# A change to a kernel

A Trainium2 kernel in raw Bass. Each change is traced through the code before it is run; then its result is given, and at the end why.

## The inputs

From the reference program:

~~~python
D_MODEL = 1024
BATCH = 1
SEQ = 1024
DEPTH = 2
GRID_W = 64
CTX_LEN = 256
HEAD_DIM = 64
BLOCK = 128
EPS = 1e-6
ROPE_BASE = 10000.0
DIFF_HEADS = 4
DIFF_V = 2 * HEAD_DIM
SWA_Q_HEADS = 8
SWA_KV_HEADS = 2
SWA_GROUP = SWA_Q_HEADS // SWA_KV_HEADS
WINDOW = 128
MLA_HEADS = 8
MLA_Q_LORA = 512
MLA_KV_LORA = 256
MLA_NOPE = 64
MLA_ROPE = 32
MLA_QK = MLA_NOPE + MLA_ROPE
MLA_V = 64
NA_HEADS = 8
NA_ROWS_MAX = 8
NA_COLS = 16
D_FF = 4 * D_MODEL
N_EVEN = (DEPTH + 1) // 2
N_ODD = DEPTH // 2
EVEN_SPLITS = (DIFF_HEADS * 2 * HEAD_DIM, DIFF_HEADS * 2 * HEAD_DIM, DIFF_HEADS * DIFF_V,
               SWA_Q_HEADS * HEAD_DIM, SWA_KV_HEADS * HEAD_DIM, SWA_KV_HEADS * HEAD_DIM)
ODD_SPLITS = (MLA_Q_LORA, MLA_KV_LORA, MLA_ROPE,
              NA_HEADS * HEAD_DIM, NA_HEADS * HEAD_DIM, NA_HEADS * HEAD_DIM)
EVEN_IN = sum(EVEN_SPLITS)
ODD_IN = sum(ODD_SPLITS)
MIX_OUT = DIFF_HEADS * DIFF_V + SWA_Q_HEADS * HEAD_DIM
kernel_name = 'hybrid_diffusion_prefix_trunk'
~~~

The reference program's inputs, by name, type and shape:

~~~text
x: float32 [1, 1024, 1024]
c: float32 [1, 1024]
ctx: float32 [1, 256, 1024]
c_ctx: float32 [1024]
ada_w: float32 [2, 1024, 6144]
ada_b: float32 [2, 6144]
norm1_g: float32 [2, 1024]
norm2_g: float32 [2, 1024]
w_out: float32 [2, 1024, 1024]
mlp_w1: float32 [2, 1024, 4096]
mlp_w2: float32 [2, 4096, 1024]
ev_w_in: float32 [1, 1024, 2304]
diff_q_g: float32 [1, 64]
diff_k_g: float32 [1, 64]
diff_lam: float32 [1, 4, 64]
diff_subln_g: float32 [1, 128]
swa_q_g: float32 [1, 64]
swa_k_g: float32 [1, 64]
swa_sink: float32 [1, 8]
od_w_in: float32 [1, 1024, 2336]
mla_qa_g: float32 [1, 512]
mla_kva_g: float32 [1, 256]
mla_wq_up: float32 [1, 512, 768]
mla_wkv_up: float32 [1, 256, 1024]
mla_q_g: float32 [1, 96]
mla_k_g: float32 [1, 96]
na_q_g: float32 [1, 64]
na_k_g: float32 [1, 64]
na_rpb: float32 [1, 8, 15, 31]
~~~

## The kernel

This version passes the check below. Parts that the changes do not touch are left out, as marked.

~~~python
from collections import namedtuple
from contextlib import ExitStack, contextmanager
import math
import numpy as np
import concourse.bass as bass
from concourse import mybir
ALU = mybir.AluOpType
ACT = mybir.ActivationFunctionType
AX = mybir.AxisListType
F32 = mybir.dt.float32
F32R = mybir.dt.float32r
P = 128
D_MODEL = 1024
KT = D_MODEL // P
SEQ = 1024
CTX = 256
TOK = SEQ + CTX
NT = TOK // P
LT = SEQ // P
GRID_W = 64
HD = 64
EPS = 1e-6
MASKED = -2.0 ** 100
DIFF_HEADS = 4
LAM_INIT = 0.8 - 0.6 * math.exp(0.0)
# ... lines 26 to 31 stand in the diff
RPB_R, RPB_C = 2 * NA_ROWS - 1, 2 * NA_COLS - 1
PADW = 2 * GRID_W - 1
def f32(ap):
    return ap.bitcast(F32)
class Phases:
    def __init__(self, nc):
        self.nc, self.before = nc, None
    @contextmanager
    def phase(self, name, sems):
        st = ExitStack()
        s = namedtuple("Semaphores", sems)(*[st.enter_context(self.nc.semaphore(f"{name}_{n}")) for n in sems.split()])
        yield s
        if self.before is not None:
            self.before[0].close()
        self.before = (st, s)
    def clear_before(self, sp):
        if self.before is not None:
            for sem in self.before[1]:
                sp.sem_clear(sem)
    def end(self):
        with self.nc.Block() as block:
            @block.sync
            def _(sp):
# ... lines 55 to 60 left out
def shape_constants():
    out = {}
    def rope(rot):
        t = np.arange(SEQ, dtype=np.int32)
        row, col = (t // GRID_W).astype(np.float32), (t % GRID_W).astype(np.float32)
# ... lines 66 to 79 left out
    before, after = np.where(c >= q, 0, MASKED), np.where(c <= q, 0, MASKED)
# ... lines 81 to 86 left out
    out["cmaskT"] = np.tile(col.T, (2, 2))
    first, last = np.zeros((2, P, P), np.float32)
# ... lines 89 to 93 left out
class Core:
    def __init__(self, nc, st, ins, out):
        self.nc, self.ins, self.out = nc, ins, out
        self.phases = Phases(nc)
        def sb(name, shape, dt=F32):
            return st.enter_context(nc.sbuf_tensor(name, shape, dt))
# ... lines 100 to 104 left out
        self.ones = sb("ones_sb", [P, P])
        self.identr = sb("identr_sb", [P, P], F32R)
        self.onesr = sb("onesr_sb", [P, P], F32R)
        self.eps = sb("eps_sb", [P, 1])
        self.ps = st.enter_context(nc.psum_tensor("ps", [P, 8, 512], F32))
# ... lines 110 to 121 left out
        self.bias = dram("rpb_bias", [GRID_W, NA_HEADS * RPB_R, GRID_W])
        self.biasT = dram("rpb_biasT", [GRID_W, RPB_R + 1, NA_HEADS, GRID_W])
def opening(k):
# ... lines 125 to 127 left out
    with k.phases.phase("open", names) as s, ExitStack() as st:
        def sb(name, shape, dt=F32):
            return st.enter_context(nc.sbuf_tensor(name, shape, dt))
        HALF = D_MODEL // 2
        HF = HALF // P
        N_HALVES = 6 * D_MODEL // HALF
        XB, WB = 4, 3
        rows = sb("rows", [48, P])
# ... lines 136 to 147 left out
        TB, CB, AB = 0, 4, 6
# ... lines 149 to 153 left out
        with nc.Block() as block:
            @block.sync
            def _(sp):
# ... lines 157 to 174 left out
            def _(pe):
# ... lines 176 to 221 left out
            def _(act):
# ... lines 223 to 254 left out
            def _(dve):
# ... lines 256 to 284 left out
                def modulation(n):
                    j, f0 = n // 2, (n % 2) * HF
                    dve.wait_ge(s.colT, n + 1)
                    part = k.ps[:, CB + n % 2, 0:2 * HF].rearrange("p (f a) -> p f a", a=2)
# ... lines 289 to 320 left out
def project(k, name, layer, w_in, col0, n_cols, units, keeps_h, sums_at=None):
# ... lines 322 to 334 left out
    RAW, LAG, MB, TB = 6, 2, 4, 4
    v_width = max(u.v for u in units)
# ... lines 337 to 341 left out
    with k.phases.phase(name, names) as s, ExitStack() as st:
        def sb(nm, shape, dt=F32):
            return st.enter_context(nc.sbuf_tensor(f"{name}_{nm}", shape, dt))
        wh, wl = sb("wh", [P, KT, n_cols], F32R), sb("wl", [P, KT, n_cols], F32R)
        raw = sb("wraw", [P, RAW, 512])
# ... lines 347 to 363 left out
        with nc.Block() as block:
            @block.sync
            def _(sp):
# ... lines 367 to 415 left out
            def _(pe):
# ... lines 417 to 438 left out
                def turn(n):
                    u, x = units[jobs[n][1]], nth_head[n]
                    pe.wait_ge(s.lo, x + 1)
                    if x >= 2:
                        pe.wait_ge(s.tc, x - 1)
                    for g in range(u.heads):
                        mm = pe.matmul(k.ps[:, TB + 2 * (x % 2) + g // 4, (g % 4) * P:(g % 4 + 1) * P],
                                       qh[:, x % 2, g].rearrange("p a d -> p (a d)"), k.identr[:], start=True, stop=True)
                    mm.then_inc(s.tr, 1)
# ... lines 448 to 454 left out
            def _(act):
                def modulate(t, tiles):
# ... lines 457 to 459 left out
                    for f in tiles:
                        a = nc.scalar.activation(h[:, f], h[:, f], ACT.Identity, scale=k.mods[:, layer, 1, f, w:w + 1],
                                                 bias=k.mods[:, layer, 0, f, w:w + 1])
# ... lines 463 to 489 left out
                def values(n):
                    u, x = units[jobs[n][1]], nth_value[n]
                    act.wait_ge(s.mm, n + 1)
                    if x >= 2:
                        act.wait_ge(vd[x % 2], 16 * (x // 2))
                    nc.scalar.copy(vst[:, x % 2, 0:u.v], k.ps[:, n % MB, u.heads * HD:u.heads * HD + u.v]).then_inc(s.vc, 1)
# ... lines 496 to 539 left out
                def low_part(n):
                    H, x = units[jobs[n][1]].heads, nth_head[n]
                    dve.wait_ge(s.hi, x + 1)
                    nc.vector.tensor_tensor(qh[:, x % 2, 0:H, 1], y[:, x % 2, 0:H * HD].rearrange("p (h d) -> p h d", d=HD),
                                            f32(qh[:, x % 2, 0:H, 0]), ALU.subtract).then_inc(s.lo, 1)
# ... lines 545 to 607 left out
            def _(pool):
# ... lines 609 to 643 left out
        self.heads_gain, self.gain_scale, self.base, self.values = heads_gain, gain_scale, base, values
        self.width, self.up = rank + extra, w_up.shape[1]
def project_low_rank(k, name, layer, w_in, q, kv):
    nc = k.nc
    H, D, R = MLA_HEADS, MLA_QK, MLA_ROPE
# ... lines 649 to 656 left out
    RT = [x.rank // P for x in ranks]
# ... lines 658 to 660 left out
    RAW, LAG = 3, 2
    IB, LB, UB, TB = (0, 7), 1, 3, 5
    names = ("gains scaled ropec hl0 hl1 wr0 wr1 wr2 whi wlo mm sql rl rli low ah alo at atc up kr kq kb ka ku kc rk kx vc "
             "sqd red y root ri yn w u yf hi lo tr tc qd0 qd1 qd2 qd3 vd")
    with k.phases.phase(name, names) as s, ExitStack() as st:
        def sb(nm, shape, dt=F32):
            return st.enter_context(nc.sbuf_tensor(f"{name}_{nm}", shape, dt))
# ... lines 668 to 671 left out
        raw = sb("raw", [P, RAW, 1024])
# ... lines 673 to 695 left out
        with nc.Block() as block:
            @block.sync
            def _(sp):
# ... lines 699 to 742 left out
            def _(pe):
# ... lines 744 to 807 left out
            def _(act):
# ... lines 809 to 833 left out
                def stage_low(n):
# ... lines 835 to 837 left out
                    rt = RT[jobs[n][1]]
# ... lines 839 to 852 left out
                def roots(n):
                    act.wait_ge(s.red, n + 1)
                    bias = k.eps[:]
                    if n in nth_value:
                        v = nth_value[n]
                        act.wait_ge(s.kb, v + 1)
                        bias = kbias[:, v % 2:v % 2 + 1]
# ... lines 860 to 895 left out
            def _(dve):
                def cut(x):
                    r, f, up = slices[x]
                    dve.wait_ge(s.whi, x + 1)
                    hi, lo = (uh[r][:, f], ul[r][:, f]) if up else (wh[r][:, f], wl[r][:, f])
# ... lines 901 to 916 left out
                def low_part(n):
                    dve.wait_ge(s.hi, n + 1)
                    nc.vector.tensor_tensor(qh[:, n % 2, :, 1], y[:], f32(qh[:, n % 2, :, 0]), ALU.subtract).then_inc(s.lo, 1)
                def heads(n):
                    (t, r), me = jobs[n], n + 1
                    values = n in nth_value
# ... lines 923 to 947 left out
                    for b in range(2):
                        nc.vector.tensor_tensor(v5(u_[:])[:, :, :, b], v5(rot)[:, :, :, 1 - b],
                                                sin[:, :, :, b].broadcast_to([P, H, 2, R // 4]), ALU.mult).then_inc(s.u, 1)
                    dve.wait_ge(s.u, 2 * x + 2)
                    nc.vector.tensor_tensor(rot, rot, rope[:, 0, t].unsqueeze(1).broadcast_to([P, H, R]), ALU.mult).then_inc(s.w, 1)
                    dve.wait_ge(s.w, x + 1)
                    nc.vector.tensor_tensor(rot, rot, u_[:], ALU.add).then_inc(s.yf, 1)
# ... lines 955 to 971 left out
            def _(pool):
# ... lines 973 to 975 left out
                for n in value_jobs:
# ... lines 977 to 980 left out
                        pool.wait_ge(s.rk, v)
                    nc.gpsimd.tensor_tensor(a, kr[:, v % 2], gain[1][:, MLA_NOPE:D], ALU.mult).then_inc(s.ka, 1)
                    pool.wait_ge(s.ka, v + 1)
                    for b in range(2):
                        nc.gpsimd.tensor_tensor(v4(u)[:, :, b], v4(a)[:, :, 1 - b], v4(rope[:, 1, t])[:, :, b], ALU.mult).then_inc(s.ku, 1)
                    pool.wait_ge(s.ku, 2 * v + 2)
                    nc.gpsimd.tensor_tensor(a, a, rope[:, 0, t], ALU.mult).then_inc(s.kc, 1)
                    pool.wait_ge(s.kc, v + 1)
                    if v:
                        pool.wait_ge(s.kx, v)
                    nc.gpsimd.tensor_tensor(done, a, u, ALU.add).then_inc(s.rk, 1)
class BiasSpread:
    NAMES = "zero rows rowsR wide wideR turned bias"
    HR = NA_HEADS * RPB_R
    def __init__(self, k, rpb):
        self.k, self.rpb = k, rpb
    def tiles(self, sb):
        self.rows, self.rowsR = sb("pad_rows", [self.HR, PADW + 1]), sb("pad_rowsR", [self.HR, PADW + 1])
        self.wide = sb("pad_wide", [self.HR, GRID_W * (PADW + 1)])
# ... lines 1000 to 1017 stand in the diff
        sp.dma_start(self.rows[:, mid:mid + RPB_C], self.rpb.rearrange("h r c -> (h r) c")).then_inc(s.rows, 16)
        for r in range(RPB_R):
            at = (RPB_R - 1 - r) * NA_HEADS
            sp.dma_start(self.rowsR[at:at + NA_HEADS, mid:mid + RPB_C], self.rpb[:, r]).then_inc(s.rowsR, 16)
        sp.wait_ge(s.wide, 1)
        sp.dma_start(self.k.bias.rearrange("c r k -> r c k"), self.falling()).then_inc(s.bias, 16)
    def last_store(self, s, sp):
        sp.wait_ge(s.turned, 1)
        sp.dma_start(self.k.biasT[:, 0:RPB_R].rearrange("k r h c -> (r h) k c"), self.turned[:]).then_inc(s.bias, 16)
class Piece:
    def __init__(self, q, runs, masks=(), bias=None):
        self.q, self.masks, self.bias = q, masks, bias
        self.tiles, self.mm, col = [], [], 0
        for key, n in runs:
            for c in range(0, n, P):
                self.tiles.append(((key + c) // P, min(P, n - c)))
            while n:
                m = min(n, 512 - col % 512)
                if self.mm and self.mm[-1][0] + self.mm[-1][2] == col and self.mm[-1][1] + self.mm[-1][2] == key and col % 512:
                    self.mm[-1] = (self.mm[-1][0], self.mm[-1][1], self.mm[-1][2] + m)
                else:
                    self.mm.append((col, key, m))
                col, key, n = col + m, key + m, n - m
        self.width = col
def window_pieces():
    out = []
    for q in range(LT):
        lo, hi = max(0, q - 1), min(LT, q + 2)
# ... lines 1046 to 1048 left out
def neighbour_pieces():
    out = []
    for q in range(LT):
        rows = [min(max(r - NA_ROWS // 2, 0), 2 * LT - NA_ROWS) for r in (2 * q, 2 * q + 1)]
        n = rows[1] - rows[0] + NA_ROWS
        n += n % 2
        out.append(Piece(q, [(SEQ, CTX), (rows[0] * GRID_W, n * GRID_W)],
                         bias=(rows[0] - 2 * q + NA_ROWS - 1, n, rows[1] > rows[0])))
# ... lines 1057 to 1063 left out
class Step:
    def __init__(self, block, key, q, n, first, last):
        self.block, self.key, self.q, self.n, self.first, self.last = block, key, q, n, first, last
def steps_of_head(pieces):
    seen = [[t for t, _ in u.tiles] for u in pieces]
    out, blocks = [], []
    for b, q0 in enumerate(range(0, len(pieces), 4)):
        tiles = range(q0, min(q0 + 4, len(pieces)))
        blocks.append((q0, len(tiles)))
        for key in [LT] + list(range(LT)) + list(range(LT + 1, NT)):
            qs = [q for q in tiles if key in seen[q]]
            if qs:
                assert qs == list(range(qs[0], qs[-1] + 1))
                out.append(Step(b, key, qs[0], len(qs), key == LT, key == NT - 1))
    return out, blocks
def attend(k, name, pieces, heads, load_head, parts, v_width, mix, mix_col, sink=None, bias=None, beside=None):
    nc = k.nc
    NQ = len(pieces)
    PAIRS = heads // 2
    BANK = 512
# ... lines 1084 to 1095 stand in the diff
    place = [V] * NU
# ... lines 1097 to 1120 stand in the diff
        top, rowsum = sb("top", [P, 2]), sb("ls", [P, 4])
        o_sb = sb("o", [P, 2, NQ, v_width])
        if sink is not None:
            sinkm, esink = sb("sinkm", [P, BLOCKS, 4]), sb("es", [P, BLOCKS, 4])
            wmask, wband = sb("wm", [P, 2, P], F32R), sb("wb", [P, 3, P], F32R)
            sinks = sb("sinks", [P, heads])
        if bias is not None:
            BR, ND = 2 * NA_ROWS - 2, NA_ROWS - 1
            raw, rawT = sb("br", [P, 2, BR, GRID_W]), sb("brT", [P, 2, ND, P])
            b_sb, bT = sb("b", [P, 2, BR, GRID_W], F32R), sb("bT", [P, 2, 2, ND, P], F32R)
            cmask, cmaskT = sb("cm", [P, GRID_W]), sb("cmT", [P, P])
            rmask = sb("rm", [P, 4, P], F32R)
        mtab = sb("mtab", [P, 5, P]) if sink is not None or bias is not None else None
        tables = 3 if sink is not None or bias is not None else 0
        if beside is not None:
            beside.tiles(sb)
        def rough_scores():
            return k.ps[:, 0:RB].rearrange("p b c -> p (b c)")
        def scores(x):
            return k.ps[:, RB + x % SB]
        def nth(i, x):
            return i * V + x + 1
        def unit_nth(i, u):
            return i * NU + u + 1
        def block_nth(i, b):
            return i * BLOCKS + b + 1
# ... lines 1147 to 1160 left out
        def added(p, t):
# ... lines 1162 to 1165 left out
            if t.key < LT and bias is not None:
                e = t.q - t.key + ND // 2
                for part in range(2):
                    out.append((t.q, t.n, bT[:, p, part, e:e + t.n].rearrange("p e q -> p (e q)")))
                for q in range(t.q, t.q + t.n):
                    if pieces[q].bias[2] and abs(t.key - q) == 2:
                        out.append((q, 1, rmask[:, 2 if t.key < q else 3]))
            return out
        with nc.Block() as block:
            @block.sync
            def _(sp):
                k.phases.clear_before(sp)
                if sink is not None:
                    sp.dma_start(mtab[:, 0:2], k.ins["wmask"]).then_inc(s.tab, 16)
                    sp.dma_start(mtab[:, 2:5], k.ins["wband"]).then_inc(s.tab, 16)
                    sp.dma_start(sinks[:], sink.unsqueeze(0).broadcast_to([P, heads])).then_inc(s.tab, 16)
                if bias is not None:
                    sp.dma_start(cmask[:], k.ins["cmask"]).then_inc(s.tab, 16)
                    sp.dma_start(cmaskT[:], k.ins["cmaskT"]).then_inc(s.tab, 16)
                    sp.dma_start(mtab[:, 0:4], k.ins["rmask"]).then_inc(s.tab, 16)
                def fetch(i, p, free):
                    if bias is not None:
                        if free:
                            wait_then_store(sp, s.bp, (i - 1) * 2 + p + 1, s.mk)
# ... lines 1190 to 1196 stand in the diff
                        fetch(0, 1, False)
                        if beside is not None:
                            beside.loads(s, sp)
                    for p in range(2):
                        if not last:
                            fetch(i + 1, p, True)
                        wait_then_store(sp, s.o, i * BLOCKS + (p + 1) * NB, s.mk)
                        dst = mix.rearrange("(t p) d -> p t d", p=P)[:, 0:NQ, bass.ds((i * 2 + p) * v_width + mix_col, v_width)]
                        sp.dma_start(dst, o_sb[:, p]).then_inc(s.st0 if p == 0 else s.st1, 16)
                    if first and beside is not None:
                        beside.last_store(s, sp)
                walk(sp, PAIRS, pair)
                if beside is not None:
                    sp.wait_ge(s.bias, 32)
                sp.wait_ge(s.st0, 16 * PAIRS)
                sp.wait_ge(s.st1, 16 * PAIRS)
            @block.tensor
# ... lines 1214 to 1219 stand in the diff
                    if u % NQ == 0:
                        pe.wait_ge(s.ld0 if p == 0 else s.ld1, i * 16 * loads + 16 * loads)
                        if bias is not None:
                            pe.wait_ge(s.bp, i * 2 + p + 1)
                    if free:
# ... lines 1225 to 1264 stand in the diff
                        mm = pe.transpose(k.ps[:, TB, j * P:j * P + v_width + 1], oT_sb[:, b % 2, j * P:(j + 1) * P],
                                          k.ident[0:v_width + 1, 0:v_width + 1])
                    mm.then_inc(s.oT, 1)
                def pair(i, first, last):
                    for x in range(V):
                        if first and x == 0:
# ... lines 1271 to 1292 stand in the diff
                    nc.scalar.activation(esink[:, b, 0:n], sinkm[:, b, 0:n], ACT.Exp).then_inc(s.es, 1)
                def exps(i, x, first):
                    t = head_steps[x % NS]
# ... lines 1296 to 1302 stand in the diff
                        act.wait_ge(s.oT, block_nth(i, b - 2))
                    n = head_blocks[b % NB][1] * P
                    nc.scalar.copy(oT_sb[:, b % 2, 0:n], k.ps[0:v_width + 1, OB, 0:n]).then_inc(s.ocp, 1)
                def pair(i, first, last):
# ... lines 1307 to 1322 stand in the diff
                    nc.vector.tensor_copy(wmask[:], mtab[:, 0:2]).then_inc(s.rt, 1)
# ... lines 1324 to 1345 stand in the diff
                        nc.vector.tensor_reduce(top[:, u % 2:u % 2 + 1], here, AX.X, ALU.max).then_inc(s.top, 1)
                        dve.wait_ge(s.top, unit_nth(i, u))
                        nc.vector.tensor_scalar(m, top[:, u % 2:u % 2 + 1], sinks[:, bass.ds(i * 2 + p, 1)], -1.0,
                                                ALU.max, ALU.mult).then_inc(s.nm, 1)
                        dve.wait_ge(s.nm, unit_nth(i, u))
                    else:
# ... lines 1352 to 1358 stand in the diff
                        if not first:
                            dve.wait_ge(s.es, block_nth(i - 1, b))
                        nc.vector.tensor_scalar(sinkm[:, b, 0:n], f32(negmax[:, b, 0:n]), sinks[:, bass.ds(i * 2 + p, 1)], None,
                                                ALU.add).then_inc(s.sm, 1)
                def result(i, b, first):
                    p, (q0, n) = b // NB, head_blocks[b % NB]
                    me = block_nth(i, b)
                    turned = k.ps[:, TB].rearrange("p (j c) -> p j c", c=P)[:, 0:n]
                    dve.wait_ge(s.oT, me)
                    total = turned[:, :, v_width]
                    if sink is not None:
                        dve.wait_ge(s.es, me)
                        nc.vector.tensor_tensor(rowsum[:, 0:n], total, esink[:, b, 0:n], ALU.add).then_inc(s.ls, 1)
                        dve.wait_ge(s.ls, me)
                        total = rowsum[:, 0:n]
                    nc.vector.reciprocal(rowsum[:, 0:n], total).then_inc(s.ri, 1)
                    dve.wait_ge(s.ri, me)
                    if not first and b % NB == 0:
# ... lines 1377 to 1396 stand in the diff
                if beside is not None:
                    beside.on_gpsimd(s, pool)
def stacked_loader(qk, q_base, k_index, v_dram, v_index, v_width, n_q):
# ... lines 1400 to 1423 stand in the diff
    def load(sp, i, p, place, placeT, sem):
        first_row = (i * 2 + p) * RPB_R + 1
        for q in range(2):
            sp.dma_start(place[q * GRID_W:(q + 1) * GRID_W],
                         k.bias[:, bass.ds(first_row - q, 2 * NA_ROWS - 2)]).then_inc(sem, 16)
            for key in range(2):
                first = 1 + q - key
                rows = k.biasT[:, first:first + 2 * NA_ROWS - 2].rearrange("k (d two) h c -> k d two h c", two=2)[:, :, 0]
                sp.dma_start(placeT[key * GRID_W:(key + 1) * GRID_W, :, q * GRID_W:(q + 1) * GRID_W],
                             rows[:, :, bass.ds(i * 2 + p, 1)].squeeze(2)).then_inc(sem, 16)
    return load
def attend_diff(k, name, ins):
    nc = k.nc
    pieces = [Piece(q, [(0, TOK)]) for q in range(LT)] + [Piece(q, [(SEQ, CTX)]) for q in range(LT, NT)]
    NQ, V, PAIRS, DV = NT, 2 * NT, DIFF_HEADS // 2, 2 * HD
    names = "ld0 ld1 lam lp lr le l1 nl S mx ex r1 c mix T ev pv r0 o st0 st1"
    with k.phases.phase(name, names) as s, ExitStack() as st:
        def sb(nm, shape, dt=F32):
            return st.enter_context(nc.sbuf_tensor(f"{name}_{nm}", shape, dt))
        q_sb = sb("q", [P, 2, 2, TOK], F32R)
        k_sb = sb("k", [P, 2, 2, 2, TOK], F32R)
        v_sb = sb("v", [P, 2, NT, DV])
        e_sb = sb("e", [P, 3, 2, TOK])
        pt_sb = sb("pt", [P, 2, NT, P])
        negmax = sb("nm", [P, 2, 2])
        rowsum = sb("ls", [P, 4, 2])
# ... lines 1450 to 1452 left out
        TB, OB = 6, 7
        def scores(b):
            return k.ps[:, 3 * b:3 * b + 3].rearrange("p b c -> p (b c)")
        def nth(i, v):
            return i * V + v + 1
# ... lines 1458 to 1468 left out
        with nc.Block() as block:
            @block.sync
            def _(sp):
                k.phases.clear_before(sp)
                sp.dma_start(lam4[:], ins["diff_lam"][0].unsqueeze(0).broadcast_to([P, 4, HD])).then_inc(s.lam, 16)
                def fetch(i, p):
                    sem = s.ld0 if p == 0 else s.ld1
                    hd = i * 2 + p
                    for m in range(2):
                        sp.dma_start(f32(q_sb[:, p, m]), k.qkA[hd * 2 + m]).then_inc(sem, 16)
                        for part in range(2):
                            for half in range(2):
                                sp.dma_start(f32(k_sb[half * HD:(half + 1) * HD, p, m, part]),
                                             k.qkA[8 + hd * 2 + m, part * HD:(part + 1) * HD]).then_inc(sem, 16)
                    sp.dma_start(v_sb[:, p], k.vA.rearrange("(t p) d -> p t d", p=P)[:, :, hd * DV:(hd + 1) * DV]).then_inc(sem, 16)
# ... lines 1484 to 1495 left out
            def _(pe):
# ... lines 1497 to 1508 left out
                def turn(i, v, c):
                    if c == 0:
                        pe.wait_ge(s.mix, nth(i, v))
                    if i or v or c:
                        pe.wait_ge(s.ev, turn_nth(i, v, c) - 1)
                    for x in range(4 * c, min(4 * c + 4, len(pieces[v % NQ].tiles))):
                        mm = pe.transpose(k.ps[:, TB, (x - 4 * c) * P:(x - 4 * c + 1) * P],
                                          e_sb[:, exp_place(i, v), 0, x * P:(x + 1) * P], k.ident[:])
                    mm.then_inc(s.T, 1)
                def values(i, v, c):
                    u = pieces[v % NQ]
                    nt = len(u.tiles)
                    pe.wait_ge(s.ev, turn_nth(i, v, c))
                    if c == 0 and (i or v):
                        pe.wait_ge(s.o, nth(i, v - 1))
                    for x in range(4 * c, min(4 * c + 4, nt)):
                        mm = pe.matmul(k.ps[:, OB, 0:DV], pt_sb[:, v % 2, x], v_sb[:, v // NQ, u.tiles[x][0]],
                                       start=(x == 0), stop=(x == nt - 1))
                    if c == turns(v) - 1:
                        mm.then_inc(s.pv, 1)
# ... lines 1529 to 1544 left out
            def _(act):
# ... lines 1546 to 1556 left out
                def evacuate(i, v, c):
# ... lines 1558 to 1560 left out
                    lo, hi = 4 * c, min(4 * c + 4, len(pieces[v % NQ].tiles))
# ... lines 1562 to 1577 left out
            def _(dve):
# ... lines 1579 to 1633 left out
def layer_end(k, name, layer, n_tok, parts, w_out, w1, w2, subln=None, following=None):
# ... lines 1635 to 1637 left out
    SB = len(chunks)
    C, F, U = FF // FFC, FFC // P, FFC // P + KT
    NP, NU = len(parts), len(parts) * KT
# ... lines 1641 to 1643 left out
    AB = A_COLS // P
    RB = 4
# ... lines 1646 to 1658 left out
    with k.phases.phase(name, names) as s, ExitStack() as st:
        def sb(nm, shape, dt=F32):
            return st.enter_context(nc.sbuf_tensor(f"{name}_{nm}", shape, dt))
# ... lines 1662 to 1664 left out
        rows = nc.alloc_sbuf_tensor_at(f"{name}_rows", [P, RB, D_MODEL], F32, offset=at)
        plain = nc.alloc_sbuf_tensor_at(f"{name}_plain", [P, F, n_tok], F32, offset=at + F * n_tok * 4)
        assert at + 2 * F * n_tok * 4 == nc.sbuf_base and RB * D_MODEL <= F * n_tok
        raw = sb("raw", [P, 2, KT, P])
# ... lines 1669 to 1679 left out
        top = at - 2 * KT * n_tok * 4
# ... lines 1681 to 1689 left out
        def nth(c, e):
            return NU + c * U + e + 1
        def x_nth(c, n):
            return NU + c * KT + n + 1
        def places(e):
# ... lines 1695 to 1697 left out
        def turned(t):
# ... lines 1699 to 1701 left out
        with nc.Block() as block:
            @block.sync
            def _(sp):
# ... lines 1705 to 1749 left out
            def _(pe):
                def turn(t):
                    if subln is None:
                        pe.wait_ge(rows_in[t % RB], 16 * (t // RB + 1))
                    else:
                        pe.wait_ge(s.yb, t + 1)
                    if t >= 2:
                        pe.wait_ge(s.lo, t - 1)
                    for f in range(KT):
                        mm = pe.transpose(turned(t)[:, f], rows[:, t % RB, f * P:(f + 1) * P], k.ident[:])
                    mm.then_inc(s.T, 1)
# ... lines 1761 to 2176 left out
~~~

## The check

Each version is built for the chip and then run in the instruction-level simulator with its race detector on. The run must end, and the outputs must be finite and agree with the reference within bounds. A version can fail by a data race, a semaphore race, a deadlock, NaN or inf, wrong values, a read of memory that it has not written, or a refusal by the build. The simulator fills memory that was never written with NaN and refuses most reads of bytes that still belong to an earlier tile. The race detector takes semaphore waits and drains, with what follows from them, as order. Queue order serves between TensorE's matmuls and transposes, except in the row-tile case below; on another engine it does not order a compute instruction's write after an earlier compute instruction's read, whatever the distance. It also counts as data races, when nothing orders them, two engines on one PSUM bank and 32-partition quadrant, reads included; two matmuls from different row tiles of one tiling mode into one bank and quadrant; and two Pool instructions in which different Q7 cores both read or both write the same 16 partitions, the cores being counted from each operand's start partition. A wait on an engine's compute instruction covers its earlier compute instructions. Most reads of SBUF or PSUM bytes last written under another tensor's name are refused, padding included.

## Change 1, to the kernel above

~~~diff
--- before.py
+++ after.py
@@ -26,6 +26,7 @@
 FF = 4 * D_MODEL
 FFC = 512
 NEXT_BANK = 5
+SLICE = 4
 MLA_HEADS, MLA_QK, MLA_NOPE, MLA_ROPE, MLA_V = 8, 96, 64, 32, 64
 MLA_QL, MLA_KVL = 512, 256
 NA_HEADS, NA_COLS, NA_ROWS = 8, 16, 8
@@ -1000,18 +1001,22 @@
         self.turned = sb("pad_turned", [self.HR, GRID_W, GRID_W])
     def falling(self):
         return self.wide[:, GRID_W - 1:GRID_W - 1 + GRID_W * PADW].rearrange("r (c j) -> r c j", c=GRID_W)[:, :, :GRID_W]
+    def in_slices(self, copy):
+        for c in range(0, GRID_W, SLICE):
+            last = copy(slice(c, c + SLICE))
+        return last
     def on_gpsimd(self, s, pool):
         nc = self.k.nc
         copies = self.wide[:].rearrange("r (c j) -> r c j", c=GRID_W)
         nc.gpsimd.memset(self.rows[:], 0.0).then_inc(s.zero, 1)
         nc.gpsimd.memset(self.rowsR[:], 0.0).then_inc(s.zero, 1)
         pool.wait_ge(s.rows, 16)
-        nc.gpsimd.tensor_copy(copies, self.rows[:].unsqueeze(1).to_broadcast([self.HR, GRID_W, PADW + 1])).then_inc(s.wide, 1)
+        self.in_slices(lambda c: nc.gpsimd.tensor_copy(copies[:, c], self.rows[:].unsqueeze(1).to_broadcast([self.HR, SLICE, PADW + 1]))).then_inc(s.wide, 1)
         pool.wait_ge(s.rowsR, 16 * RPB_R)
         pool.wait_ge(s.bias, 16)
-        nc.gpsimd.tensor_copy(copies, self.rowsR[:].unsqueeze(1).to_broadcast([self.HR, GRID_W, PADW + 1])).then_inc(s.wideR, 1)
+        self.in_slices(lambda c: nc.gpsimd.tensor_copy(copies[:, c], self.rowsR[:].unsqueeze(1).to_broadcast([self.HR, SLICE, PADW + 1]))).then_inc(s.wideR, 1)
         pool.wait_ge(s.wideR, 1)
-        nc.gpsimd.tensor_copy(self.turned[:], self.falling().rearrange("r c j -> r j c")).then_inc(s.turned, 1)
+        self.in_slices(lambda c: nc.gpsimd.tensor_copy(self.turned[:, :, c], self.falling()[:, c].rearrange("r c j -> r j c"))).then_inc(s.turned, 1)
     def loads(self, s, sp):
         sp.wait_ge(s.zero, 2)
         mid = (PADW - RPB_C) // 2
@@ -1084,12 +1089,14 @@
     head_steps, head_blocks = steps_of_head(pieces)
     NS, NB = len(head_steps), len(head_blocks)
     V, NU, BLOCKS = 2 * NS, 2 * NQ, 2 * NB
-    PT = 4
+    split = parts == "three"
+    PT, LAG = 4, 3 if split else 2
     assert V % PT == 0
     wide = max(p.width for p in pieces)
     RB = -(-wide // BANK)
     SB = 2 if RB == 3 else 4
     OB, TB = 6, 7
+    EB = 5 if RB == 3 else TB
     loads = load_head(None, None, None, None, None, None)
     last_step = [max(x for x in range(V) if (x // NS) * NB + head_steps[x % NS].block == b) for b in range(BLOCKS)]
     first_step = [0] + [x + 1 for x in last_step[:-1]]
@@ -1097,24 +1104,36 @@
     for u in 2 * list(reversed(range(NU))):
         b = (u // NQ) * NB + u % NQ // 4
         following = place[u + 1] if u + 1 < NU else place[0] + V
-        place[u] = min(first_step[b] - 2, following - max(1, NS // NQ))
+        place[u] = min(first_step[b] - 3, following - max(1, NS // NQ))
     def maxima_at(x):
         return [(n, u) for n in range(2) for u in range(NU) if place[u] + n * V == x]
+    def extremes_at(x):
+        return [(n, b) for n in range(2) for b in range(BLOCKS) if first_step[b] - 1 + n * V == x]
+    def biases_at(x):
+        return [(n, p, y) for n in range(2) for p in range(2) for y in range(4) if place[p * NQ] - 8 + y + n * V == x]
     def blocks_at(x, later):
         return [(n, b) for n in range(2) for b in range(BLOCKS) if last_step[b] + later == x + n * V]
     def after(later):
         return [b for b in range(BLOCKS) if last_step[b] + later >= V]
-    names = "ld0 ld1 st0 st1 tab rt vone R top nm sm dg S ex pv ocp oT es ls ri o mk bl0 bl1 bh bp"
+    names = "ld0 ld1 st0 st1 tab rt vone kone vh vl R top nm sm dg xp row S pf ex lo pv ocp oT es ls ri o mk bl0 bl1 bh bp"
     if beside is not None:
         names += " " + beside.NAMES
     with k.phases.phase(name, names) as s, ExitStack() as st:
         def sb(nm, shape, dt=F32):
             return st.enter_context(nc.sbuf_tensor(f"{name}_{nm}", shape, dt))
-        rows = MLA_QK if parts == "three" else P
-        q_sb = sb("q", [rows, 2, 2 if parts == "three" else 1, TOK], F32R)
-        k_sb = sb("k", [rows, 2, 2, TOK], F32R)
+        D = MLA_QK if split else HD
+        if split:
+            q_sb, k_sb = sb("q", [D + 1, 2, 2, TOK], F32R), sb("k", [D + 1, 2, 2, TOK], F32R)
+            q_top, k_top = q_sb[:, :, 0], k_sb[:, :, 0]
+        else:
+            q_sb, k_sb = sb("q", [2 * D, 2, 1, TOK], F32R), sb("k", [2 * D, 2, 1, TOK], F32R)
+            q_ext, k_ext = sb("qe", [D + 1, 2, TOK], F32R), sb("ke", [D + 1, 2, TOK], F32R)
+            q_top, k_top = q_ext[:], k_ext[:]
         v_sb = sb("v", [P, 2, NT, v_width + 1])
         pt_sb = sb("pt", [P, PT, BANK])
+        if split:
+            vh, vl = sb("vh", [P, 2, NT, v_width + 1], F32R), sb("vl", [P, 2, NT, v_width + 1], F32R)
+            ph, pl = sb("ph", [P, PT, BANK], F32R), sb("pl", [P, PT, BANK], F32R)
         diag = sb("diag", [P, BLOCKS, 4, P], F32R)
         negmax = sb("nm", [P, BLOCKS, 4], F32R if sink is not None else F32)
         oT_sb = sb("oT", [v_width + 1, 2, BANK])
@@ -1190,7 +1209,8 @@
                         bias(sp, i, p, raw[:, p], rawT[:, p], s.bl0 if p == 0 else s.bl1)
                     if free:
                         wait_then_store(sp, s.pv, (i - 1) * V + (p + 1) * NS, s.mk)
-                    load_head(sp, i, p, (q_sb[:, p], k_sb[:, p], v_sb[:, p, :, 0:v_width]), None, s.ld0 if p == 0 else s.ld1)
+                    more = (None, None) if split else (q_top[0:D, p], k_top[0:D, p])
+                    load_head(sp, i, p, (q_sb[:, p], k_sb[:, p], v_sb[:, p, :, 0:v_width], *more), None, s.ld0 if p == 0 else s.ld1)
                 def pair(i, first, last):
                     if first:
                         fetch(0, 0, False)
@@ -1214,6 +1234,7 @@
             def _(pe):
                 if tables:
                     pe.wait_ge(s.rt, 1 if sink is None else 2)
+                pe.wait_ge(s.kone, 1)
                 pe.wait_ge(s.vone, 1)
                 def rough(i, u, free):
                     p, piece = u // NQ, pieces[u % NQ]
@@ -1225,40 +1246,59 @@
                         pe.wait_ge(s.top, unit_nth(i, u - 1))
                     for c, key, n in piece.mm:
                         more = [m for m in rough_added(p, piece) if c <= m[0] < c + n]
-                        mm = pe.matmul(rough_scores()[:, c:c + n], q_sb[:, p, 0, piece.q * P:(piece.q + 1) * P],
-                                       k_sb[:, p, 0, key:key + n], start=True, stop=not more)
+                        r = D if split else 2 * D
+                        mm = pe.matmul(rough_scores()[:, c:c + n], q_sb[0:r, p, 0, piece.q * P:(piece.q + 1) * P],
+                                       k_sb[0:r, p, 0, key:key + n], start=True, stop=not more)
                         for y, (col, w, addend) in enumerate(more):
                             mm = pe.matmul(rough_scores()[:, col:col + w], k.identr[:], addend, start=False, stop=(y == len(more) - 1))
                     mm.then_inc(s.R, 1)
+                def extreme(i, b, free, first):
+                    p, (q0, n) = b // NB, head_blocks[b % NB]
+                    pe.wait_ge(s.dg, unit_nth(i, p * NQ + q0 + n - 1))
+                    if free:
+                        pe.wait_ge(s.row, block_nth(i, b - 1))
+                    if EB == TB and (b >= 2 or not first):
+                        pe.wait_ge(s.o, block_nth(i, b - 2))
+                    pe.matmul(k.ps[:, EB, 0:n * P], k.onesr[:], diag[:, b, 0:n].rearrange("p e q -> p (e q)"),
+                              start=True, stop=True).then_inc(s.xp, 1)
                 def score(i, x, first):
                     p, t = x // NS, head_steps[x % NS]
                     b = p * NB + t.block
-                    q0, nq = head_blocks[t.block]
+                    keys, qs = slice(t.key * P, (t.key + 1) * P), slice(t.q * P, (t.q + t.n) * P)
                     out = scores(x)[:, 0:t.n * P]
-                    prods = ((0, 0), (1, 0), (0, 1)) if parts == "three" else ((0, 0), (1, 0))
+                    prods = ((1, 0), (0, 1)) if split else ((0, 0),)
+                    r = D if split else 2 * D
                     if not (first and x < SB):
                         pe.wait_ge(s.ex, nth(i, x - SB))
                     for y, (kp, qp) in enumerate(prods):
-                        pe.matmul(out, k_sb[:, p, kp, t.key * P:(t.key + 1) * P], q_sb[:, p, qp, t.q * P:(t.q + t.n) * P],
-                                  start=(y == 0), stop=False)
+                        pe.matmul(out, k_sb[0:r, p, kp, keys], q_sb[0:r, p, qp, qs], start=(y == 0), stop=False)
                     for q, n, addend in added(p, t):
                         pe.matmul(scores(x)[:, (q - t.q) * P:(q - t.q + n) * P], k.identr[:], addend, start=False, stop=False)
                     if t.first:
-                        pe.wait_ge(s.dg, unit_nth(i, p * NQ + q0 + nq - 1))
-                    pe.matmul(out, k.onesr[:], diag[:, b, t.q - q0:t.q - q0 + t.n].rearrange("p e q -> p (e q)"),
-                              start=False, stop=True).then_inc(s.S, 1)
+                        pe.wait_ge(s.row, block_nth(i, b))
+                    pe.matmul(out, k_top[:, p, keys], q_top[:, p, qs], start=False, stop=True).then_inc(s.S, 1)
                 def values(i, x, first):
                     x = x % V
                     p, t = x // NS, head_steps[x % NS]
                     b = p * NB + t.block
                     q0 = head_blocks[t.block][0]
-                    pe.wait_ge(s.ex, nth(i, x))
+                    if split:
+                        pe.wait_ge(s.lo, nth(i, x))
+                        if x % NS == 0:
+                            pe.wait_ge(s.vl, i * 2 + p + 1)
+                    else:
+                        pe.wait_ge(s.ex, nth(i, x))
                     if t.first and not (first and b == 0):
                         pe.wait_ge(s.ocp, block_nth(i, b - 1))
-                    pe.matmul(k.ps[0:v_width + 1, OB, (t.q - q0) * P:(t.q - q0 + t.n) * P], v_sb[:, p, t.key],
-                              pt_sb[:, x % PT, 0:t.n * P], start=t.first, stop=t.last).then_inc(s.pv, 1)
-                def turn(i, b, first):
+                    prods = ((vh, ph), (vl, ph), (vh, pl)) if split else ((v_sb, pt_sb),)
+                    for y, (v, e) in enumerate(prods):
+                        mm = pe.matmul(k.ps[0:v_width + 1, OB, (t.q - q0) * P:(t.q - q0 + t.n) * P], v[:, p, t.key],
+                                       e[:, x % PT, 0:t.n * P], start=(t.first and y == 0), stop=(t.last and y == len(prods) - 1))
+                    mm.then_inc(s.pv, 1)
+                def turn(i, b, first, final=False):
                     pe.wait_ge(s.ocp, block_nth(i, b))
+                    if EB == TB and not final:
+                        pe.wait_ge(s.row, block_nth(i, b + 1))
                     if not (first and b == 0):
                         pe.wait_ge(s.o, block_nth(i, b - 1))
                     for j in range(head_blocks[b % NB][1]):
@@ -1271,22 +1311,37 @@
                             for u in range(NU):
                                 if place[u] < 0:
                                     rough(0, u, u > 0)
+                            extreme(0, 0, False, True)
                         score(i, x, first)
                         for n, u in maxima_at(x):
                             if not (last and n):
                                 rough(i + n, u, True)
-                        for n, b in blocks_at(x, 3):
+                        for n, b in extremes_at(x):
+                            if not (last and n):
+                                extreme(i + n, b, True, first and not n)
+                        for n, b in blocks_at(x, LAG + 1):
                             if not (first and n):
                                 turn(i - n, b, first)
-                        if not (first and x < 2):
-                            values(i - 1 if x < 2 else i, x - 2, first)
+                        if not (first and x < LAG):
+                            values(i - 1 if x < LAG else i, x - LAG, first)
                 walk(pe, PAIRS, pair)
-                values(PAIRS - 1, V - 2, False)
-                values(PAIRS - 1, V - 1, False)
-                for b in after(3):
-                    turn(PAIRS - 1, b, False)
+                for x in range(V - LAG, V):
+                    values(PAIRS - 1, x, False)
+                for b in after(LAG + 1):
+                    turn(PAIRS - 1, b, False, b == BLOCKS - 1)
             @block.scalar
             def _(act):
+                if split:
+                    act.wait_ge(s.vone, 1)
+                def extreme_row(i, b, free):
+                    p, (q0, n) = b // NB, head_blocks[b % NB]
+                    act.wait_ge(s.xp, block_nth(i, b))
+                    if free:
+                        act.wait_ge(s.S, nth(i - 1, last_step[b]))
+                    nc.scalar.copy(q_top[D:D + 1, p, q0 * P:(q0 + n) * P], k.ps[D:D + 1, EB, 0:n * P]).then_inc(s.row, 1)
+                def values_high(i, p):
+                    act.wait_ge(s.ld0 if p == 0 else s.ld1, i * 16 * loads + 16 * loads)
+                    nc.scalar.copy(vh[:, p], v_sb[:, p]).then_inc(s.vh, 1)
                 def sink_exp(i, b):
                     act.wait_ge(s.sm, block_nth(i, b))
                     n = head_blocks[b % NB][1]
@@ -1296,7 +1351,11 @@
                     act.wait_ge(s.S, nth(i, x))
                     if not (first and x < PT):
                         act.wait_ge(s.pv, nth(i, x - PT))
-                    nc.scalar.activation(pt_sb[:, x % PT, 0:t.n * P], scores(x)[:, 0:t.n * P], ACT.Exp).then_inc(s.ex, 1)
+                    if split:
+                        nc.scalar.activation(pt_sb[:, x % PT, 0:t.n * P], scores(x)[:, 0:t.n * P], ACT.Exp).then_inc(s.pf, 1)
+                        nc.scalar.activation(ph[:, x % PT, 0:t.n * P], scores(x)[:, 0:t.n * P], ACT.Exp).then_inc(s.ex, 1)
+                    else:
+                        nc.scalar.activation(pt_sb[:, x % PT, 0:t.n * P], scores(x)[:, 0:t.n * P], ACT.Exp).then_inc(s.ex, 1)
                 def take_sums(i, b, first):
                     act.wait_ge(s.pv, nth(i, last_step[b]))
                     if not (first and b < 2):
@@ -1307,16 +1366,24 @@
                     for x in range(V):
                         if sink is not None and x in first_step:
                             sink_exp(i, first_step.index(x))
+                        if first and x == 0:
+                            extreme_row(0, 0, False)
                         exps(i, x, first)
-                        for n, b in blocks_at(x, 2):
+                        for n, b in extremes_at(x):
+                            if not (last and n):
+                                extreme_row(i + n, b, n or not first)
+                        if split and x % NS == 0:
+                            values_high(i, x // NS)
+                        for n, b in blocks_at(x, LAG):
                             if not (first and n):
                                 take_sums(i - n, b, first and not n)
                 walk(act, PAIRS, pair)
-                for b in after(2):
+                for b in after(LAG):
                     take_sums(PAIRS - 1, b, False)
             @block.vector
             def _(dve):
                 nc.vector.memset(v_sb[:, :, :, v_width:], 1.0).then_inc(s.vone, 1)
+                nc.vector.tensor_copy(k_top[D:D + 1], k.ones[D:D + 1, 0:1].unsqueeze(2).broadcast_to([1, 2, TOK])).then_inc(s.kone, 1)
                 if tables:
                     dve.wait_ge(s.tab, 16 * tables)
                 if sink is not None:
@@ -1324,22 +1391,24 @@
                     nc.vector.tensor_copy(wband[:], mtab[:, 2:5]).then_inc(s.rt, 1)
                 if bias is not None:
                     nc.vector.tensor_copy(rmask[:], mtab[:, 0:4]).then_inc(s.rt, 1)
-                def head_bias(i, p, free):
-                    dve.wait_ge(s.bl0 if p == 0 else s.bl1, i * 6 * 16 + 6 * 16)
-                    if free:
-                        dve.wait_ge(s.S, nth(i - 1, (p + 1) * NS - 1))
-                    nc.vector.tensor_tensor(b_sb[:, p], raw[:, p], cmask[:].unsqueeze(1).broadcast_to([P, BR, GRID_W]), ALU.add)
-                    nc.vector.tensor_tensor(rawT[:, p], rawT[:, p], cmaskT[:].unsqueeze(1).broadcast_to([P, ND, P]),
-                                            ALU.add).then_inc(s.bh, 1)
-                    dve.wait_ge(s.bh, i * 4 + 2 * p + 1)
-                    nc.vector.tensor_copy(bT[:, p, 0], rawT[:, p]).then_inc(s.bh, 1)
-                    dve.wait_ge(s.bh, i * 4 + 2 * p + 2)
-                    nc.vector.tensor_tensor(bT[:, p, 1], rawT[:, p], f32(bT[:, p, 0]), ALU.subtract).then_inc(s.bp, 1)
+                def head_bias(i, p, y, free):
+                    if y == 0:
+                        dve.wait_ge(s.bl0 if p == 0 else s.bl1, i * 6 * 16 + 6 * 16)
+                        if free:
+                            dve.wait_ge(s.S, nth(i - 1, (p + 1) * NS - 1))
+                        nc.vector.tensor_tensor(b_sb[:, p], raw[:, p], cmask[:].unsqueeze(1).broadcast_to([P, BR, GRID_W]), ALU.add)
+                    elif y == 1:
+                        nc.vector.tensor_tensor(rawT[:, p], rawT[:, p], cmaskT[:].unsqueeze(1).broadcast_to([P, ND, P]),
+                                                ALU.add).then_inc(s.bh, 1)
+                    elif y == 2:
+                        dve.wait_ge(s.bh, i * 4 + 2 * p + 1)
+                        nc.vector.tensor_copy(bT[:, p, 0], rawT[:, p]).then_inc(s.bh, 1)
+                    else:
+                        dve.wait_ge(s.bh, i * 4 + 2 * p + 2)
+                        nc.vector.tensor_tensor(bT[:, p, 1], rawT[:, p], f32(bT[:, p, 0]), ALU.subtract).then_inc(s.bp, 1)
                 def maximum(i, u, first):
                     p, q = u // NQ, u % NQ
                     b, j = p * NB + q // 4, q % 4
-                    if bias is not None and q == 0:
-                        head_bias(i, p, not first)
                     dve.wait_ge(s.R, unit_nth(i, u))
                     here, m = rough_scores()[:, 0:pieces[q].width], negmax[:, b, j:j + 1]
                     if sink is not None:
@@ -1352,7 +1421,7 @@
                         nc.vector.tensor_reduce(m, here, AX.X, ALU.max, negate=True).then_inc(s.top, 1)
                         dve.wait_ge(s.top, unit_nth(i, u))
                     if not first:
-                        dve.wait_ge(s.S, nth(i - 1, last_step[b]))
+                        dve.wait_ge(s.xp, block_nth(i - 1, b))
                     nc.vector.tensor_scalar(diag[:, b, j], k.ident[:], f32(m), None, ALU.mult).then_inc(s.dg, 1)
                     n = head_blocks[b % NB][1]
                     if sink is not None and j == n - 1:
@@ -1377,20 +1446,39 @@
                         dve.wait_ge(s.st0 if p == 0 else s.st1, i * 16)
                     nc.vector.tensor_tensor(o_sb[:, p, q0:q0 + n], turned[:, :, 0:v_width],
                                             rowsum[:, 0:n].unsqueeze(2).broadcast_to([P, n, v_width]), ALU.mult).then_inc(s.o, 1)
+                def values_low(i, p):
+                    dve.wait_ge(s.vh, i * 2 + p + 1)
+                    nc.vector.tensor_tensor(vl[:, p], v_sb[:, p], f32(vh[:, p]), ALU.subtract).then_inc(s.vl, 1)
+                def low_part(i, x):
+                    x = x % V
+                    n = head_steps[x % NS].n * P
+                    dve.wait_ge(s.ex, nth(i, x))
+                    nc.vector.tensor_tensor(pl[:, x % PT, 0:n], pt_sb[:, x % PT, 0:n], f32(ph[:, x % PT, 0:n]), ALU.subtract).then_inc(s.lo, 1)
                 def pair(i, first, last):
                     for x in range(V):
                         if first and x == 0:
+                            for y in range(4 if bias is not None else 0):
+                                head_bias(0, 0, y, False)
                             for u in range(NU):
                                 if place[u] < 0:
                                     maximum(0, u, True)
+                        if split and not (first and x == 0):
+                            low_part(i - 1 if x == 0 else i, x - 1)
+                        if split and x % NS == 1:
+                            values_low(i, x // NS)
+                        for n, p, y in biases_at(x) if bias is not None else ():
+                            if not (last and n):
+                                head_bias(i + n, p, y, n or not first)
                         for n, u in maxima_at(x):
                             if not (last and n):
                                 maximum(i + n, u, first and not n)
-                        for n, b in blocks_at(x, 3):
+                        for n, b in blocks_at(x, LAG + 1):
                             if not (first and n):
                                 result(i - n, b, first)
                 walk(dve, PAIRS, pair)
-                for b in after(3):
+                if split:
+                    low_part(PAIRS - 1, V - 1)
+                for b in after(LAG + 1):
                     result(PAIRS - 1, b, False)
             @block.gpsimd
             def _(pool):
@@ -1400,24 +1488,25 @@
     def load(sp, i, p, places, _, sem):
         if sp is None:
             return 6
-        q_sb, k_sb, v_sb = places
+        q_sb, k_sb, v_sb, q_top, k_top = places
         h, kh, vh = i * 2 + p, k_index(i, p), v_index(i, p)
         one = lambda x: qk[bass.ds(x, 1)].squeeze(0)
         sp.dma_start(f32(q_sb[:, 0, 0:n_q]), one(h + q_base)[:, 0:n_q]).then_inc(sem, 16)
-        for part in range(2):
-            for half in range(2):
-                sp.dma_start(f32(k_sb[half * HD:(half + 1) * HD, part]), one(kh)[part * HD:(part + 1) * HD]).then_inc(sem, 16)
+        for half in range(2):
+            sp.dma_start(f32(k_sb[half * HD:(half + 1) * HD, 0]), one(kh)[0:HD]).then_inc(sem, 16)
+        sp.dma_start(f32(q_top[:, 0:n_q]), one(h + q_base)[0:HD, 0:n_q]).then_inc(sem, 16)
+        sp.dma_start(f32(k_top), one(kh)[HD:2 * HD]).then_inc(sem, 16)
         sp.dma_start(v_sb, v_dram.rearrange("(t p) d -> p t d", p=P)[:, :, bass.ds(vh * v_width, v_width)]).then_inc(sem, 16)
     return load
 def parts_loader(k):
     def load(sp, i, p, places, _, sem):
         if sp is None:
             return 3
-        q_sb, k_sb, v_sb = places
+        q_sb, k_sb, v_sb, _, _ = places
         h = i * 2 + p
         one = lambda x: k.qkC[bass.ds(x, 1)].squeeze(0).rearrange("a r q -> r a q")
-        sp.dma_start(f32(q_sb[:, :, 0:SEQ]), one(h)[:, :, 0:SEQ]).then_inc(sem, 16)
-        sp.dma_start(f32(k_sb), one(h + MLA_HEADS)).then_inc(sem, 16)
+        sp.dma_start(f32(q_sb[0:MLA_QK, :, 0:SEQ]), one(h)[:, :, 0:SEQ]).then_inc(sem, 16)
+        sp.dma_start(f32(k_sb[0:MLA_QK]), one(h + MLA_HEADS)).then_inc(sem, 16)
         sp.dma_start(v_sb, k.vC.rearrange("(t p) d -> p t d", p=P)[:, :, bass.ds(h * MLA_V, MLA_V)]).then_inc(sem, 16)
     return load
 def bias_loader(k):
~~~

### Trace

1. The hunks in order.
- Constants: `SLICE = 4`.
- `BiasSpread`: three Pool copies become 16 slices each, with one increment on the last slice.
- `attend` set-up: `split`, `LAG` 3 or 2, `EB` 5 or `TB`, `place` now using `first_step[b] - 3`, new `extremes_at` and `biases_at`, and semaphores kone, vh, vl, xp, row, pf, lo.
- Tiles: q and k gain row D (split), or `qe`/`ke` are added; vh, vl, ph, pl are added for split.
- SP: `fetch` passes the extra places.
- PE: `kone` wait, `extreme` into bank `EB`, the last score matmul over D+1 rows, three value products, and an extra wait in `turn`.
- ACT: `extreme_row`, `values_high`, a second Exp.
- DVE: ones row, `head_bias` cut in four and moved out of `maximum`, diag guarded by `xp`, `values_low`, `low_part`.
- Loaders: row ranges and an added `q_top`/`k_top` load.

2. Pool slices. 64 / 4 = 16 slices, each of shape [120, 4, 128]. All operands start at partition 0, so every Q7 core keeps its own partitions. `turned[:, :, c]` takes `falling()[:, c]` rearranged to `r j c`, and the shapes agree. A wait on the last slice covers the earlier ones. `falling()` needs 63 + 64*127 = 8191 of 8192 elements. This closes.

3. Loader counts. Stacked: q 1, k halves 2, q_top 1, k_top 1, v 1, which is 6 and equals `return 6`. Parts: 3. Row D is not touched by these loads: `q_top[0:D, p]`, `q_sb[0:MLA_QK, ...]`. The ones row is written once by DVE, and PE waits on `kone`. Row D of q comes from `extreme_row`, waited through `s.row`. D is 64 or 96, a quadrant start in both cases. This closes.

4. Banks. MLA: width 1280, RB = 3, scores in banks 3 and 4, `EB` = 5, free of `OB` 6 and `TB` 7. Neighbour: width 256 + 10*64 = 896, RB = 2, scores in 2 to 5, `EB` = `TB` = 7. Window: 256 + 384 = 640, RB = 2, `EB` = 7. In the last two cases `extreme` and `turn` alternate on bank 7. Does the issue order agree with the waits?

5. The waits on bank 7. `extreme(b)` is issued at `first_step[b] - 1` and waits `s.o >= block_nth(i, b - 2)`. `turn(b)` is issued at `last_step[b] + 3` (LAG = 2). Within one x, extremes come before turns. So `turn(b-2)` must have x below that of `extreme(b)`: last_step[b-2] + 3 < last_step[b-1], meaning block b-1 must hold at least four steps.

6. Neighbour block lengths. q0 to q3 read tiles 0 to 5 plus two context tiles: 8 steps. q4 to q7 read tiles 2 to 7 plus two: 8 steps. NS = 16, V = 32. `turn(0)` is at 10 and `extreme(2)` at 15. This closes for neighbours.

7. Window block lengths. Part of `window_pieces` is left out. The printed code limits what it can be. `stacked_loader` takes `n_q` for the query columns, `steps_of_head` uses `min(q0 + 4, len(pieces))`, and the sink branch tests `j == n - 1` with n from `head_blocks`; a ragged block is provided for. Layer 0 also computes context queries, as `attend_diff` does with `[Piece(q, [(SEQ, CTX)]) for q in range(LT, NT)]`. Ten pieces give blocks of 4, 4 and 2 queries. Blocks 0 and 1 have 5 latent key tiles plus 2, so 7 steps each; block 2 has keys 8 and 9 only, so 2 steps. NS = 16, V = 32, and V % 4 = 0.

8. With lengths 7, 7, 2: last_step = [6, 13, 15, 22, 29, 31], first_step = [0, 7, 14, 16, 23, 30]. Extremes of the first pair are at prologue, 6, 13, 15, 22, 29. Turns are at 9, 16, 18, 25. At x = 15 PE issues `extreme(0, 3)` with b = 3, so `if EB == TB and (b >= 2 or not first)` holds and it waits `s.o >= block_nth(0, 1)` = 2. The second increment of `s.o` comes from `result(0, 1)`, which waits `s.oT >= 2`. That increment is in `turn(0, 1)`, issued by PE at x = 16, behind the blocked wait. Only `turn(0)` has run, so `s.o` stays at 1. PE, DVE and then ACT stop for ever. No timing avoids this cycle.

9. Could an earlier `s.o` increment fill the count? `result` is its only source, one per block. It cannot.

10. The moved bias work, for neighbours. `place` walked back with NS // NQ = 2: u 15 to 12 give 21, 19, 17, 15; u 11 to 8 give 13, 11, 9, 7; u 7 to 4 give 5, 3, 1, -1; u 3 to 0 give -3, -5, -7, -9. The second pass leaves them unchanged. `biases_at` puts p = 1 at `place[8] - 8 + y` = -1, 0, 1, 2. Is y = 0 run for the first pair? The prologue calls only `head_bias(0, 0, y, False)`, and n = 0 at x = -1 never comes up. So `head_bias(0, 1, 0)` is missing: `b_sb[:, 1]` is unwritten in pair 0, and the `bl1` wait is skipped, so y = 1 at x = 0 touches `rawT[:, 1]` with nothing ordering it after the DMA. This is a second fault, in layer 1.

11. Remaining places, MLA. NS = 20 and LAG = 3: `values(x-3)` waits `lo`, given by DVE at x-2. `ex` for x-PT is guarded by `pv`, and `pl` is written after `ex(x)`, which already waited `pv(x-4)`. The new vh and vl follow `ld` and `vh`. `pf` precedes `ex` on ACT, so a wait on `ex` covers the first Exp. Rewriting vh for the next pair comes after new loads, which wait `pv`. Split gains 16 KiB for ph/pl and 10.2 KiB for vh/vl, small against 208 KiB, though the total cannot be formed since other tiles are left out.

12. Weighing. The deadlock of step 8 lies in layer 0's window attention and is met on every schedule if context queries are pieces there, which the ragged-block code supports. The fault of step 10 comes later, in layer 1; were the window without context blocks, it would be met as a race or an unwritten read. The forecast is a hang: PE waits for `s.o` 2 before issuing the transpose that leads to it.

Verdict before the run: it deadlocks (chance of passing: 4 in 100).

### Result

The version deadlocked.

~~~text
DeadlockException: Deadlock detected!
simulate(): machine quiescent with 18 timeline(s) still parked — deadlock:
  Core 0: PE waits for DVE, DVE waits for PE.
  The program has branches, so an instruction said to be still to come may never run.
  Core 0: PE is stuck at I-4409 (Matmult, kernel.py:1262): ab_o (Sem236) is 1 and must be >= 2. DVE I-6101 (TensorTensor, kernel.py:1447) would add 1, but comes 3 instructions after I-6096, where DVE is stuck; 16 more instructions would add to it.
  Core 0: DVE is stuck at I-6096 (EventSemaphore, just before kernel.py:1440): ab_oT (Sem232) is 1 and must be >= 2. PE I-4422 (Matmult, kernel.py:1305) would add 1, but comes 8 instructions after I-4409, where PE 
~~~

## Trying a fix

Step 8 found it: the Matmult at line 1262 is `extreme(0, 3)`, wanting ab_o 2 while ab_o and ab_oT are 1. Its fixed `b - 2` must become the turns already issued, which also covers the next pair's block 0. Step 10's missing `head_bias(0, 1, 0, False)` is added.

~~~diff
--- before.py
+++ after.py
@@ -1258,6 +1258,8 @@
                     if free:
                         pe.wait_ge(s.row, block_nth(i, b - 1))
-                    if EB == TB and (b >= 2 or not first):
-                        pe.wait_ge(s.o, block_nth(i, b - 2))
+                    x = first_step[b] - 1
+                    done = sum(y + LAG + 1 < x for y in last_step) - sum(y + LAG + 1 >= x + V for y in last_step)
+                    if EB == TB and (done > 0 or not first):
+                        pe.wait_ge(s.o, block_nth(i, done - 1))
                     pe.matmul(k.ps[:, EB, 0:n * P], k.onesr[:], diag[:, b, 0:n].rearrange("p e q -> p (e q)"),
                               start=True, stop=True).then_inc(s.xp, 1)
@@ -1458,6 +1460,6 @@
                     for x in range(V):
                         if first and x == 0:
-                            for y in range(4 if bias is not None else 0):
-                                head_bias(0, 0, y, False)
+                            for p, y in [(p, y) for p in range(2) for y in range(4) if bias is not None and place[p * NQ] - 8 + y < 0]:
+                                head_bias(0, p, y, False)
                             for u in range(NU):
                                 if place[u] < 0:
~~~

With lengths 7, 7, 2 the blocks' counts become -2, 0, 1, 1, 3, 4, each exactly the turns issued before that extreme. `turn(0, 1)` at x = 16 follows `score(16)`, whose wait on `s.row` covers block 3, so bank 7 stays ordered. For neighbours the counts equal the old ones, and the prologue adds only `head_bias(0, 1, 0, False)`, whose `bl1` load is fetched at the start. What remains is a hidden fault in the split path or its values. Chance of passing: 80 in 100.

The patched version passed the check.

The run confirms that the hang is gone, and the check found no race or wrong value; the patched version was not run on a chip. The patch cures the cycle with the waits bank 7 needs and gives up no part of the change. The forecast's "each exactly the turns issued before" fails for -2 in the first pair: counts start at the pair, so -2 is right for a later pair's block 0, while the first pair has no turn before it and skips the wait. The forecast's lengths rest on left-out lines of `window_pieces`. The `head_bias` hunk was not tested alone.

## Why change 1 failed

A wait on an in-order engine blocks everything behind it, so its count may not include an increment that needs an instruction behind the wait. That comes from the code: a turn must be issued before `result` can raise `s.o`. Before the change the `diag` matmul went straight into the score bank, so bank 7 held only transposes and needed no such wait. A chip would hang too, since the Trainium skill's page on debugging hangs lists unsatisfiable semaphore waits as a cause.

The trace in hindsight. Step 8 decided it. Step 7 rested on left-out lines of `window_pieces`; the deadlock supports its third block, since two blocks of seven steps would put `extreme` for b = 3 at 20, after the turn at 16.

Step 2 is false in "each of shape [120, 4, 128]": the `turned` slices are [120, 64, 4].

Step 10's second fault recounts correctly. The patched version issues every part whose place is below 0 in the prologue, so it lacks that fault. The fault's own effect was not run.

To carry over. When a new wait on an in-order engine counts increments that depend on that engine's own instructions, as where two interleaved jobs share one PSUM bank, compare the issue slots of waiter and releaser for every block length, the shortest block included. Here the block between them had to hold at least four steps, and by the lengths of step 7 one held two.
